# A change to a kernel

A Trainium2 kernel in raw Bass. Each change is traced through the code before it is run; then its result is given, and at the end why.

## The inputs

From the reference program:

~~~python
D_MODEL = 1024
BATCH = 1
SEQ = 512
DEPTH = 1
CHUNK = 64
N_META = 16
D_MIX = D_MODEL
HEAD_DIM = 64
LRU_WIDTH = D_MIX // 4
LRU_HEADS = LRU_WIDTH // HEAD_DIM
CONV_A = 4
LRU_C = 8.0
FOX_WIDTH = D_MIX // 2
FOX_HEADS = FOX_WIDTH // HEAD_DIM
Q_BLOCK = 128
RWKV_WIDTH = D_MIX - LRU_WIDTH - FOX_WIDTH
RWKV_HEADS = RWKV_WIDTH // HEAD_DIM
W_RANK = 64
A_RANK = 64
G_RANK = 128
V_RANK = 32
GN_EPS = 64e-5
A_COLS = 2 * LRU_WIDTH
B_COLS = 3 * FOX_WIDTH + FOX_HEADS
C_COLS = 3 * RWKV_WIDTH + W_RANK + A_RANK + G_RANK
D_IN = A_COLS + B_COLS + C_COLS
C_SPLITS = (RWKV_WIDTH, 2 * RWKV_WIDTH, 3 * RWKV_WIDTH, 3 * RWKV_WIDTH + W_RANK, 3 * RWKV_WIDTH + W_RANK + A_RANK)
D_FF = 2816
CONV_F = 3
EPS = 1e-6
DEPTH_2 = 2
GRID_W = 64
CTX_LEN = 256
A_Q_HEADS = 8
A_KV_HEADS = 2
A_GROUP = A_Q_HEADS // A_KV_HEADS
A_WINDOW = 128
A_BLOCK = 128
B_HEADS = 4
NA_ROWS = 8
NA_COLS = 16
C_CHANNELS = 256
C_CONV_WIDTH = 31
A_Q_W = A_Q_HEADS * HEAD_DIM
A_KV_W = A_KV_HEADS * HEAD_DIM
def setup_inputs(seed=0):
    out = dict(first_inputs(seed))
    for name, value in second_inputs(seed + 1).items():
        if name != "x":
            out[name + "_2"] = value
    return out
def setup_inputs(seed=0):
    import zlib
    import numpy as np
    out = dict(_drawn_inputs(seed))
    spreads = {}
    factors = {'lru_gate_a_b': 29.652,
     'lru_gate_x_b': 8.0,
     'rwkv_w_up': 8.0,
     'rwkv_ln_b': 5.088,
     'ctx_2': 7.267,
     'c_ctx_2': 2.995,
     'b_mod_2': 8.0,
     'a_sink_2': 42.024,
     'nat_bias_2': 64.0,
     'conv_b_2': 8.0,
     'conv_ln_g_2': 22.104,
     'conv_ln_b_2': 53.144}
    for name, (base, spread) in spreads.items():
        noise = np.random.default_rng([zlib.crc32(name.encode()), seed]).standard_normal(out[name].shape)
        drawn = base * np.exp(spread * noise) if base else spread * noise
        out[name] = jnp.asarray(drawn.astype(out[name].dtype))
    for name, factor in factors.items():
        out[name] = (out[name] * factor).astype(out[name].dtype)
    return out
~~~

## The kernel

This version passes the check below. Parts that the changes do not touch are left out, as marked.

~~~python
import collections
from contextlib import ExitStack
import numpy as np
import concourse.bass as bass
from concourse import mybir
F32 = mybir.dt.float32
ALU = mybir.AluOpType
ACT = mybir.ActivationFunctionType
AX = mybir.AxisListType
P = 128
D = 1024
KD = D // P
SEQ = 512
N_META = 16
T1 = SEQ + N_META
HALF1 = T1 // 2
HD = 64
BANK = 512
NEG = -1e30
LRU_W = 256
FOX_W = 512
FOX_HEADS = FOX_W // HD
# ... lines 23 to 27 left out
NCH = T1 // CH
CPT = P // CH
EXP_HALF = float(np.exp(-0.5))
GN_EPS = 64e-5
RMS_EPS = 1e-6
CTX = 256
T2 = SEQ + CTX
NT2 = T2 // P
NTL = SEQ // P
LAYERS = 2
# ... lines 38 to 40 left out
N_EXP = 16
CAP_L = 2 * SEQ // N_EXP
CAP_C = 2 * CTX // N_EXP
# ... lines 44 to 50 left out
BIAS_ROWS = 2 * GRID_H - 1
BIAS_PAD = 128
RING = 8
LENT = (3, 7)
CHUNK = 2048
def constants():
    p = np.arange(P)
    f = np.float32
    parts = {}
    parts["ident"] = np.eye(P)
# ... lines 61 to 66 stand in the diff
    upper_in = same & (p[:, None] <= p[None, :])
    lower = same & (p[:, None] > p[None, :])
    parts["mask_u"] = np.concatenate([-1.0 * upper, 1.0 * upper], 1)
    parts["mask_o"] = np.concatenate([-1.0 * upper_in, 1.0 * upper_in], 1)
    parts["mask_l"] = -1.0 * lower
    parts["chunk_of"] = (p[:, None] // CH == np.arange(CPT)[None, :])
    parts["eye_head"] = (p[:, None] % HD == np.arange(HD)[None, :])
    parts["scan_keep"] = np.broadcast_to(np.arange(T1) % CH != 0, (P, T1))
    first_only = len(parts)
    parts["iota"] = np.broadcast_to(np.arange(CAP_L), (P, CAP_L))
    parts["token"] = p[:, None] + P * np.arange(NT2)[None, :]
    parts["low_half"] = (p[:, None] % HD) // CAP_C
    parts["band"] = np.concatenate([np.where(p[None, :] >= p[:, None], 0, -NEG), np.zeros((P, P + CTX)),
# ... lines 80 to 105 left out
        at, n = {}, 0
# ... lines 107 to 122 left out
    at, n = {}, 0
    for name in names:
        at[name] = n
# ... lines 126 to 137 left out
        self.sem, self.base = sem, 0
    def of(self, n):
        return self.base + n
    def close(self, n):
        self.base += n
class Steps:
    def __init__(self, eng, sem):
        self.eng, self.sem, self.n = eng, sem, 0
# ... lines 146 to 148 left out
    def free(self, ins):
        ins.then_inc(self.sem, 1)
        self.n += 1
# ... lines 152 to 156 left out
class Stream:
# ... lines 158 to 164 left out
        self.ahead, self.loads = [], None
        self.freed_by = {}
        self.before, self.turn = [], []
# ... lines 168 to 187 left out
    def issue(self, sp):
        for dst, src in self.ahead:
            sp.dma_start(dst, src).then_inc(self.loads, 16)
# ... lines 191 to 206 left out
    out, at = [], 0
# ... lines 208 to 220 left out
        def _(pe):
            for i, g in enumerate(groups):
                for n in g.get("needs", ()):
                    k.stream.wait(pe, n)
                if "after" in g:
                    pe.wait_ge(*g["after"])
                if i >= places:
                    before = i - places
                    free = free_v if before % 2 == 0 else free_s
                    pe.wait_ge(free.sem, free.of(turn(before)))
                for out, lhsT, rhs, start, stop in g.get("mm", ()):
                    mm = pe.matmul(out, lhsT, rhs, start=start, stop=stop, skip_group_check=True)
                for out, src, n in g.get("tr", ()):
                    mm = pe.transpose(out, src, k.c("ident")[0:n, 0:n])
                mm.then_inc(ready.sem, 1)
                for n in g.get("last", ()):
                    k.stream.freed(n, ready.sem, ready.of(i + 1))
        @block.vector
        def _(dve):
            steps = k.steps(dve, "v")
            if beside:
                beside[0](dve, steps)
            for i in range(0, len(groups), 2):
                dve.wait_ge(ready.sem, ready.of(i + 1))
                finish(steps, free_v.sem, evacuate(k, "v", i, steps))
            dve.wait_ge(free_v.sem, free_v.of((len(groups) + 1) // 2))
        @block.scalar
        def _(act):
            steps = k.steps(act, "s")
            if beside:
                beside[1](act, steps)
            for i in range(1, len(groups), 2):
                act.wait_ge(ready.sem, ready.of(i + 1))
                finish(steps, free_s.sem, evacuate(k, "s", i, steps))
            if len(groups) > 1:
                act.wait_ge(free_s.sem, free_s.of(len(groups) // 2))
        @block.sync
        def _(sp):
            k.stream.issue(sp)
# ... lines 260 to 269 left out
def copy_out(k, who, out, src, scale=None, bias=None):
    nc = k.nc
    if who == "v":
# ... lines 273 to 276 left out
        if scale is None:
            return nc.vector.tensor_scalar(out, src, bias, None, ALU.add)
        return nc.vector.tensor_scalar(out, src, scale, bias, ALU.mult, ALU.add)
# ... lines 280 to 282 left out
    if bias is not None:
        kw["bias"] = bias
    return nc.scalar.activation(out, src, ACT.Identity, **kw)
def load(k, pairs):
    loads = k.sig["load"]
    with k.nc.Block() as block:
        @block.sync
        def _(sp):
            for dst, src in pairs:
                sp.dma_start(dst, src).then_inc(loads.sem, 16)
# ... lines 293 to 305 stand in the diff
        for c in range(0, KD, 4):
            bank = len(groups) % 8
            groups.append(dict(places=8, tr=[(k.ps[0:P, bank, j * P:j * P + n], src[:, (c + j) * P:(c + j + 1) * P], n)
                                             for j in range(4)]))
            todo.append((bank, c, n, at, which))
    def take(k, who, i, steps):
        bank, c, n, at, which = todo[i]
        return [copy_out(k, who, dst[:, c + j, at:at + n], k.ps[:, bank, j * P:j * P + n],
                         scale(which, c + j), bias(which, c + j) if bias else None) for j in range(4)]
# ... lines 315 to 339 left out
        l, at = batch // 2, n * (batch % 2)
        dst = k.mod[:, l, at:at + n, :].rearrange("p (j b) w -> p j b w", b=2)
        src = bank[:, 2 * P:2 * P + 64].rearrange("p (b j w) -> p j b w", b=2, w=2)[:, 0:self.BATCH]
        add = k.b_mod[:, l, at:at + n].rearrange("p (j b) -> p j b", b=2).unsqueeze(3).to_broadcast([P, self.BATCH, 2, 2])
        return dve.tensor_tensor(dst, src, add, ALU.add)
PROB = 2 * T2
def attention(k, pairs, prob, before=None):
# ... lines 347 to 350 left out
    N = len(pairs)
    NB = len(prob)
    with ExitStack() as ctx:
        sb = k.alloc(ctx)
# ... lines 355 to 358 left out
        S = [k.psf[:, 2 * BANK * h:2 * BANK * (h + 1)] for h in range(2)]
# ... lines 360 to 364 left out
        with nc.Block() as block:
# ... lines 366 to 464 left out
            def _(act):
# ... lines 466 to 487 left out
                act.wait_ge(pt_ready.sem, pt_ready.of(N))
            @block.sync
            def _(sp):
                k.stream.issue(sp)
# ... lines 492 to 497 left out
def rms_scale(k, jobs):
    nc = k.nc
    squared, rooted, meant = k.sig["squared"], k.sig["rooted"], k.sig["meant"]
    with ExitStack() as ctx:
        sb = k.alloc(ctx)
        junk = sb("junk", [P, 2, D])
        ssq = sb("ssq", [P, 8])
        root = sb("root", [P, 8])
        with nc.Block() as block:
            @block.scalar
            def _(act):
                def root_of(i):
                    n = jobs[i][2]
                    act.wait_ge(meant.sem, meant.of(i + 1))
                    act.activation(root[0:n, i:i + 1], ssq[0:n, i:i + 1], ACT.Sqrt).then_inc(rooted.sem, 1)
                for i, (x, out, n, gain, res) in enumerate(jobs):
                    if i >= 2:
                        act.wait_ge(squared.sem, squared.of(i - 1))
                    act.activation(junk[0:n, i % 2, :], x, ACT.Square,
                                   accum_out=ssq[0:n, i:i + 1]).then_inc(squared.sem, 1)
                    if i >= 1:
                        root_of(i - 1)
                root_of(len(jobs) - 1)
            @block.vector
            def _(dve):
                steps = k.steps(dve, "v")
                def scale(i):
                    x, out, n, gain, res = jobs[i]
                    dve.wait_ge(rooted.sem, rooted.of(i + 1))
                    steps(dve.reciprocal(root[0:n, i:i + 1], root[0:n, i:i + 1]))
                    if gain is None:
                        steps.free(dve.tensor_scalar(out, x, root[0:n, i:i + 1], None, ALU.mult))
                    else:
                        steps(dve.scalar_tensor_tensor(out, x, root[0:n, i:i + 1], gain, ALU.mult, ALU.mult))
                        steps.free(dve.tensor_tensor(res, out, res, ALU.add))
                for i, (x, out, n, gain, res) in enumerate(jobs):
                    dve.wait_ge(squared.sem, squared.of(i + 1))
                    dve.tensor_scalar(ssq[0:n, i:i + 1], ssq[0:n, i:i + 1], 1.0 / D, RMS_EPS, ALU.mult,
                                      ALU.add).then_inc(meant.sem, 1)
                    if i >= 1:
                        scale(i - 1)
                scale(len(jobs) - 1)
                steps.join()
            @block.sync
            def _(sp):
                k.stream.issue(sp)
    for s in (squared, rooted, meant):
        s.close(len(jobs))
def halves(ap):
    return ap.rearrange("p (h t) -> p h t", h=2)
def first_block(k):
    nc = k.nc
    stream, c1 = k.stream, k.c1
    with ExitStack() as outer:
        hT = k.hT
        with ExitStack() as ctx:
            sb = k.alloc(ctx)
            OT = sb("OT", [P, 2, T1])
            mixed = sb("mixed", [P, 9, 2, T1])
            xt = k.h1
            flat = xt[:, :, :].rearrange("p t d -> p (t d)")
            forget = flat[0:FOX_HEADS, NT2 * D - T1:NT2 * D]
# ... lines 560 to 585 stand in the diff
        sb = k.alloc(ctx)
        Wend = sb("Wend", [P, 2, NCH])
        with ExitStack() as inner:
            mixer_inputs(k, k.alloc(inner), hT, OT, G, bonusT, kap, bet, kti, rho, bend, kend, vv, Wend, forget)
# ... lines 590 to 596 stand in the diff
def places_of_tokens():
    return [(0, N_META)] + [(N_META + P * j, P) for j in range(NTL)]
def mixer_inputs(k, sb, hT, OT, G, bonusT, kap, bet, kti, rho, bend, kend, vv, Wend, forget):
    nc, c1, c, stream = k.nc, k.c1, k.c, k.stream
    ps = k.ps
    sg_ = k.sig
    ready, taken = sg_["product"], sg_["taken_s"]
    shifted, activated, summed, read_s, read_v = (sg_[n] for n in ("tokens_shifted", "low", "made", "moved", "taken_v"))
    decays, exps, squares, crossed = (sg_[n] for n in ("fine", "fin2", "meant", "meant2"))
    conved, forgot, logged, scaled, tanhed, doubled, rooted, mixed = (sg_[n] for n in (
        "conved", "forgot", "logged", "scaled", "tanhed", "doubled", "rooted", "lru_done"))
    spilled = k.spilled
    pc = sb("pc", [P, 8, T1 + 1])
    t1 = sb("t1", [P, 6, T1])
    cum = sb("cum", [P, 2, T1])[:, :, :]
    logs = sb("logs", [FOX_HEADS, 2, T1])
    stage = sb("stage", [P, STAGES, T1])
# ... lines 614 to 617 left out
    flat = k.h1[:, :, :].rearrange("p t d -> p (t d)")
    PAD = 3
    ya, u, rg, ig = (flat[:, 2 * T1 * i:2 * T1 * (i + 1)].rearrange("p (g t) -> p g t", g=2) for i in range(4))
    at = 8 * T1
# ... lines 622 to 640 left out
    with nc.Block() as block:
        @block.tensor
        def _(pe):
            def project(i):
# ... lines 645 to 650 left out
                if kind == "v":
                    at, m = tokens[j]
                    s = stream.slot(n).rearrange("p (k c) -> p k c", k=KD)
                    for c_ in range(KD):
                        mm = pe.matmul(ps[0:m, bank, 0:256], hT[:, c_, at:at + m], s[:, c_, :], start=c_ == 0, stop=c_ == KD - 1,
                                       skip_group_check=True)
# ... lines 657 to 666 left out
            def product(j, lhsT, rhs):
# ... lines 668 to 674 left out
                for h in range(2):
                    mm = pe.matmul(ps[:, bank + h, 0:HALF1], lhsT, rhs[:, h * HALF1:(h + 1) * HALF1], start=True, stop=True,
                                   skip_group_check=True)
# ... lines 678 to 705 left out
        def _(act):
            steps = k.steps(act, "s")
            def evacuate(i):
# ... lines 709 to 720 left out
                else:
                    m = i - FIRST_STORE
                    if m >= STAGES:
                        s = spilled[m % STAGES]
                        act.wait_ge(s.sem, s.of(16 * (m // STAGES)))
# ... lines 726 to 732 left out
            def read(j, out, func, **kw):
                act.wait_ge(summed.sem, summed.of(j + 1))
                act.activation(halves(out), small(j), func, **kw).then_inc(read_s.sem, 1)
# ... lines 736 to 738 left out
            for i in range(len(jobs)):
# ... lines 740 to 757 left out
                elif i == 5:
                    act.wait_ge(decays.sem, decays.of(3))
                    act.activation(kap, sg, ACT.Exp, scale=-EXP_HALF).then_inc(exps.sem, 1)
                    act.activation(kend, bend, ACT.Exp, scale=-EXP_HALF).then_inc(exps.sem, 1)
# ... lines 762 to 780 left out
                elif i == 20:
                    act.wait_ge(doubled.sem, doubled.of(1))
                    act.activation(w, w, ACT.Sqrt).then_inc(rooted.sem, 1)
            act.wait_ge(rooted.sem, rooted.of(1))
            act.wait_ge(taken.sem, taken.of(len(jobs)))
        @block.vector
        def _(dve):
# ... lines 788 to 861 left out
            for g in range(2):
                dve.wait_ge(summed.sem, summed.of(8 + g + 1))
                dve.tensor_tensor(halves(bonusT[:, g, :]), small(8 + g), halves(vv[:, g, :]), ALU.mult).then_inc(read_v.sem, 1)
# ... lines 865 to 880 left out
            dve.wait_ge(rooted.sem, rooted.of(1))
# ... lines 882 to 886 left out
            dve.tensor_tensor(ig, w, ya, ALU.mult).then_inc(mixed.sem, 1)
            dve.wait_ge(mixed.sem, mixed.of(1))
        @block.gpsimd
        def _(pool):
            def store(m):
                i = FIRST_STORE + m
                n, j, kind, x = jobs[i]
                pool.wait_ge(taken.sem, taken.of(i + 1))
                if kind == "v":
                    t, at = tokens[j][1], SPILL_V + j * FOX_W + 256 * x
                    y = pool.dma_start(k.spill[0:t, at:at + 256], stage[0:t, m % STAGES, 0:256])
                else:
                    at = (SPILL_Q if kind == "q" else SPILL_K) + x * T1
                    y = pool.dma_start(k.spill[:, at:at + T1], stage[:, m % STAGES, :])
                y.then_inc(spilled[m % STAGES].sem, 16)
            for m in range(STORES):
# ... lines 903 to 908 stand in the diff
    for s in (ready, taken):
# ... lines 910 to 916 stand in the diff
    read_s.close(12)
    decays.close(3)
# ... lines 919 to 925 stand in the diff
    NT = NTL + 1
    ns = [P] * NTL + [N_META]
    m = k.h1[:, :, :].rearrange("p a c -> p (a c)")[:, 0:5 * H * P].rearrange("p (a h t) -> p a h t", a=5, h=H)
    q = sb("pw", [P, 3, H, P])
    tkn = sb("tok", [P, 4, RW])
    w = sb("tk", [P, 3, RW])
# ... lines 932 to 939 left out
    made, moved, lifted, widened = (k.sig[n] for n in ("made", "moved", "lifted", "widened"))
    chained, stepped, written = (k.sig[n] for n in ("chained", "stepped", "out_taken"))
    multiplied, collected = k.sig["multiplied"], k.sig["collected"]
    MADE, CHAIN, OUT, MOD = 0, 4, 6, 7
    def steps_of(t):
        n, it = ns[t], t % 2
# ... lines 946 to 958 left out
        def grams(kinds):
            def pe2(pe):
                for a, (l, r) in enumerate(kinds):
                    for p in range(2):
                        for g in range(2):
                            col = ((a % 2) * 2 + g) * P
                            mm = pe.matmul(ps[0:n, 2 * (a // 2) + p, col:col + n], hp(l, g, p), hp(r, g, p), start=True, stop=True,
                                           skip_group_check=True)
# ... lines 967 to 981 left out
        def mm4(bank, lhs, rhs):
            def f(pe):
                for h in range(H):
                    mm = pe.matmul(ps[0:n, bank, h * P:h * P + n], lhs[0:n, h, 0:n], rhs[0:n, h, 0:n], start=True, stop=True,
                                   skip_group_check=True)
# ... lines 987 to 1062 left out
    S = len(lists[0])
    at = lambda t, s: S * t + s + 1
# ... lines 1065 to 1074 left out
    copied, folded = k.sig["copied"], k.sig["folded"]
    with nc.Block() as block:
        @block.tensor
        def _(pe):
            def stage(t, s):
                if s >= 1:
                    pe.wait_ge(moved.sem, moved.of(at(t, s - 1)))
                    pe.wait_ge(lifted.sem, lifted.of(at_act(t, s - 1)))
                elif t >= 1:
                    pe.wait_ge(moved.sem, moved.of(at(t - 1, S - 1)))
                    pe.wait_ge(lifted.sem, lifted.of(at_act(t - 1, S - 1)))
# ... lines 1086 to 1088 left out
            def link(i):
# ... lines 1090 to 1092 left out
                if ch == 0:
                    pe.wait_ge(moved.sem, moved.of(at(t, S - 1)))
                    pe.wait_ge(lifted.sem, lifted.of(at_act(t, S - 1)))
# ... lines 1096 to 1110 left out
                if i + 1 in (CPT * (t + 1), NCH):
                    mm.then_inc(k.sig["out"].sem, 1)
            for n, (t, s, i) in enumerate(slots):
# ... lines 1114 to 1118 left out
                if batch < BATCHES and j < BATCH:
                    chunk = BATCH * batch + j
                    if chunk == 0:
                        pe.wait_ge(copied.sem, copied.of(1))
                    elif j == 0:
                        pe.wait_ge(collected.sem, collected.of(batch))
                    modulation.multiply(pe, chunk, ps[:, MOD, :]).then_inc(multiplied.sem, 1)
                    k.stream.freed(modulation.chunks[chunk], multiplied.sem, multiplied.of(chunk + 1))
                elif batch < BATCHES:
                    pe.wait_ge(copied.sem, copied.of(batch + 2))
                    modulation.fold(pe, rows, ps[:, MOD, :]).then_inc(folded.sem, 1)
        @block.vector
        def _(dve):
# ... lines 1132 to 1136 left out
            for n, (t, s, i) in enumerate(slots):
                if t is not None:
# ... lines 1139 to 1141 left out
                    steps.tell(moved.sem)
                if i is not None:
# ... lines 1144 to 1148 left out
                    if i + 1 in (CPT * (u + 1), NCH):
                        m_ = ns[u]
                        dve.wait_ge(k.sig["out"].sem, k.sig["out"].of(u + 1))
# ... lines 1152 to 1154 left out
                if batch < BATCHES and j == BATCH:
                    dve.wait_ge(folded.sem, folded.of(batch + 1))
                    modulation.collect(dve, batch, ps[:, MOD, :]).then_inc(collected.sem, 1)
            dve.wait_ge(written.sem, written.of(NT))
            dve.wait_ge(collected.sem, collected.of(BATCHES))
        @block.scalar
        def _(act):
            steps = k.steps(act, "s")
            def expand(t):
                n = ns[t]
                if t >= 1:
                    act.wait_ge(made.sem, made.of(at(t - 1, S - 1)))
                act.wait_ge(moved.sem, moved.of(at(t, 0)))
# ... lines 1168 to 1173 left out
            steps.tell(copied.sem)
            for n, (t, s, i) in enumerate(slots):
# ... lines 1176 to 1181 left out
                if batch < BATCHES and j == BATCH - 1:
# ... lines 1183 to 1185 left out
                    act.copy(rows[:, :], ps[:, MOD, 0:2 * P]).then_inc(copied.sem, 1)
                if t is not None and s == 0:
                    expand(t)
            act.wait_ge(copied.sem, copied.of(BATCHES + 1))
        @block.sync
        def _(sp):
# ... lines 1192 to 1197 stand in the diff
    widened.close(NT)
    chained.close(NCH - 1)
    stepped.close(NCH)
    for x in (written, k.sig["out"]):
        x.close(NT)
    multiplied.close(BATCH * BATCHES)
# ... lines 1204 to 1280 stand in the diff
    steps(dve.reciprocal(w, w))
    steps(dve.tensor_tensor(tmp, tmp, w, ALU.mult))
    steps(dve.tensor_tensor(lnw, lnw, tmp, ALU.add))
def forgetting(k, qT, kT, v, decay, mixT):
    c = k.c
    place = places_of_tokens()
    def forbid(t):
        at, n = place[t]
        def work(dve, steps):
            x = decay[0:n, :, at:at + n]
            steps(dve.tensor_tensor(x, x, c("causal")[0:n, 0:n].unsqueeze(1).to_broadcast([n, FOX_HEADS, n]), ALU.add))
# ... lines 1292 to 1294 left out
        at, n = place[t]
# ... lines 1296 to 1306 left out
        sb = k.alloc(ctx)
        attention(k, pairs, [sb("prob", [P, PROB])[:, :] for _ in range(3)])
def mix_out(k, sb, mixT, OT, hT):
    nc, c, c1, ps, psf, stream = k.nc, k.c, k.c1, k.ps, k.psf, k.stream
# ... lines 1311 to 1321 left out
    eps = sb("eps", [P, 1])
    made, copied, taken, rooted, summed = (k.sig[n] for n in ("made", "low", "taken_v", "rooted", "added"))
    rescaled, normed, turned, moved_v, moved_s = (k.sig[n] for n in ("fine", "normed", "turned", "moved", "taken_s"))
    loads = k.sig["load"]
# ... lines 1326 to 1334 left out
    with nc.Block() as block:
        @block.tensor
        def _(pe):
# ... lines 1338 to 1360 left out
            for half in range(2):
                for c_ in range(KD):
                    q = 32 * (c_ % 4)
                    mm = pe.matmul(ps[q:q + 32, 6 + half, :], lhs(c_, 0, 32), weights(half, c_), start=c_ < 4, stop=c_ >= 4,
                                   skip_group_check=True)
            mm.then_inc(made.sem, 1)
            pe.wait_ge(copied.sem, copied.of(1))
            for half in range(2):
                mm = pe.matmul(ps[0:SEEN, 4 + half, :], c("fold")[:, N_META - SEEN:N_META], part[:, half, :], start=True, stop=True,
                               skip_group_check=True)
# ... lines 1371 to 1383 left out
        def _(act):
            steps = k.steps(act, "s")
            def root(which, e, src):
# ... lines 1387 to 1389 left out
                act.activation(q, q, ACT.Sqrt, scale=1.0 / D, bias=eps[0:n, :]).then_inc(rooted.sem, 1)
# ... lines 1391 to 1410 left out
            steps.tell(copied.sem)
# ... lines 1412 to 1456 left out
        def _(sp):
            stream.issue(sp)
# ... lines 1459 to 1471 left out
def feed_down(k, sb, actT):
    nc, c, ps, psf, stream = k.nc, k.c, k.ps, k.psf, k.stream
# ... lines 1474 to 1480 left out
    eps = sb("eps", [P, 2])
# ... lines 1482 to 1485 left out
    ready, done, taken, rooted, meant, rooted2 = (k.sig[n] for n in ("product", "made", "taken_v", "rooted", "meant2", "rooted2"))
    shifted, normed, turned, moved_v, moved_s = (k.sig[n] for n in ("shifted", "normed", "turned", "moved", "taken_s"))
    loads = k.sig["load"]
# ... lines 1489 to 1495 left out
    with nc.Block() as block:
        @block.tensor
        def _(pe):
# ... lines 1499 to 1518 left out
            def moved(n):
# ... lines 1520 to 1547 left out
        def _(act):
            steps = k.steps(act, "s")
            def root(j):
# ... lines 1551 to 1554 left out
            def norm(t):
# ... lines 1556 to 1558 left out
                act.activation(u[:, t, :], y[:, t, :], ACT.Identity, scale=rstd[:, t:t + 1],
                               bias=shift[:, t:t + 1]).then_inc(normed.sem, 1)
# ... lines 1561 to 1636 left out
        def _(sp):
            stream.issue(sp)
# ... lines 1639 to 1644 left out
def feed_up(k, sb, hT, actT):
# ... lines 1646 to 1651 left out
    ready, copied, conved, gelued, mixed = (k.sig[x] for x in ("product", "taken_s", "fine", "low", "taken_v"))
    with nc.Block() as block:
        @block.tensor
        def _(pe):
            for j in range(FT):
                n = k.stream.take()
                k.stream.wait(pe, n)
                if j >= 2:
                    pe.wait_ge(copied.sem, copied.of(j - 1))
                for gv in range(2):
                    w = column_chunk(k, n, gv)
                    for c_ in range(KD):
                        for h in range(2):
                            mm = pe.matmul(k.ps[:, 4 * (j % 2) + 2 * gv + h, 0:HALF], w(c_),
                                           hT[:, c_, FIRST + h * HALF:FIRST + (h + 1) * HALF], start=c_ == 0, stop=c_ == KD - 1,
                                           skip_group_check=True)
                mm.then_inc(ready.sem, 1)
                k.stream.freed(n, ready.sem, ready.of(j + 1))
        @block.scalar
        def _(act):
            steps = k.steps(act, "s")
            def gelu(j):
                act.wait_ge(conved.sem, conved.of(j + 1))
                g = conv[:, j % 2, 0, :]
                act.activation(g, g, ACT.Gelu_apprx_tanh).then_inc(gelued.sem, 1)
            for j in range(FT):
                act.wait_ge(ready.sem, ready.of(j + 1))
                if j >= 2:
                    act.wait_ge(conved.sem, conved.of(j - 1))
                for gv in range(2):
                    b = 4 * (j % 2) + 2 * gv
                    steps.free(act.copy(halves(raw[:, j % 2, gv, :]), k.ps[:, b:b + 2, 0:HALF]))
                steps.tell(copied.sem)
                if j >= 1:
                    gelu(j - 1)
            gelu(FT - 1)
            act.wait_ge(gelued.sem, gelued.of(FT))
# ... lines 1689 to 1715 left out
        def _(sp):
            k.stream.issue(sp)
# ... lines 1718 to 1723 left out
        sb = k.alloc(ctx)
        const2, cols2 = k.const2, k.cols2
        at = {n: (const2, v) for n, v in CONSTS[2][1].items()}
        first, k.at = k.c, at
# ... lines 1728 to 1741 left out
    ready, taken, meant, rooted = sg["product"], sg["taken_v"], sg["meant"], sg["rooted"]
    meant2, rooted2, normed, made, moved = sg["meant2"], sg["rooted2"], sg["normed"], sg["made"], sg["moved"]
# ... lines 1744 to 1753 left out
        sb = k.alloc(ctx)
# ... lines 1755 to 1869 left out
                def _(pool):
                    for t in range(nt):
                        pool.wait_ge(normed.sem, normed.of(t + 1))
                        pool.dma_start(keep[P * t:P * t + P, :], u[:, t, :]).then_inc(sg["kept"].sem, 16)
            @block.sync
            def _(sp):
                k.stream.issue(sp)
                if store is not None:
                    for t in range(nt):
                        sp.wait_ge(normed.sem, normed.of(t + 1))
                        sp.dma_start(store(t), x[:, t, :]).then_inc(stored.sem, 16)
                    sp.wait_ge(stored.sem, stored.of(16 * nt))
# ... lines 1882 to 1897 left out
    ready, totalled, meant, rooted, normed, stored, loads = (sg[n] for n in ("product", "squared", "meant", "rooted", "normed", "stored", "load"))
    with ExitStack() as ctx:
        sb = k.alloc(ctx)
        mean = sb("mean", [P, nt])
        rstd = sb("rstd", [P, nt])
        eps = sb("eps", [P, 1])
# ... lines 1904 to 1906 left out
            def _(pe):
                for t in range(nt):
                    for half in range(2):
                        bank = k.ps[:, 2 * t + half, :]
                        pe.matmul(bank, k.c("ident"), total[:, t, half * BANK:(half + 1) * BANK], start=True, stop=False,
                                  skip_group_check=True)
                        mm = placed(pe, t, half, bank)
                    mm.then_inc(ready.sem, 1)
            @block.scalar
            def _(act):
                steps = k.steps(act, "s")
                steps(act.activation(eps[:, :], k.one, ACT.Identity, scale=LN_EPS))
                for t in range(nt + 1):
                    if t < nt:
                        act.wait_ge(ready.sem, ready.of(t + 1))
                        act.activation(x[:, t, :], sum_of(t), ACT.Identity, accum_out=mean[:, t:t + 1]).then_inc(totalled.sem, 1)
                    if t >= 1:
                        r = rstd[:, t - 1:t]
                        act.wait_ge(meant.sem, meant.of(t))
                        steps(act.activation(x[:, t - 1, :], sum_of(t - 1), ACT.Square, bias=mean[:, t - 1:t], accum_out=r))
                        act.activation(r, r, ACT.Sqrt, scale=1.0 / D, bias=eps[:, :]).then_inc(rooted.sem, 1)
            @block.vector
            def _(dve):
                steps = k.steps(dve, "v")
                dve.wait_ge(loads.sem, loads.of(32))
                for t in range(nt + 1):
                    if t < nt:
                        m = mean[:, t:t + 1]
                        dve.wait_ge(totalled.sem, totalled.of(t + 1))
                        dve.tensor_scalar(m, m, -1.0 / D, None, ALU.mult).then_inc(meant.sem, 1)
                    if t >= 1:
                        s = t - 1
                        r, y = rstd[:, s:s + 1], x[:, s, :]
                        dve.wait_ge(rooted.sem, rooted.of(s + 1))
                        steps(dve.reciprocal(r, r))
                        steps(dve.scalar_tensor_tensor(y, sum_of(s), mean[:, s:s + 1], gb[:, 0, :], ALU.add, ALU.mult))
                        dve.scalar_tensor_tensor(y, y, r, gb[:, 1, :], ALU.mult, ALU.add).then_inc(normed.sem, 1)
                dve.wait_ge(normed.sem, normed.of(nt))
            @block.sync
            def _(sp):
                k.stream.issue(sp)
                for t in range(nt):
                    sp.wait_ge(normed.sem, normed.of(t + 1))
                    sp.dma_start(k.out[0, P * t:P * t + P, :], x[:, t, :]).then_inc(stored.sem, 16)
                sp.wait_ge(stored.sem, stored.of(16 * nt))
# ... lines 1952 to 1956 left out
    made, moved, loads = k.sig["made"], k.sig["moved"], k.sig["load"]
# ... lines 1958 to 1963 left out
        def _(sp):
            for i in range(2):
                sp.dma_start(gb[:, i, :], k.dram["rows2"][l, i].partition_broadcast(P)).then_inc(loads.sem, 16)
            k.stream.issue(sp)
            sp.wait_ge(loads.sem, loads.of(32))
        @block.vector
        def _(dve):
            steps = k.steps(dve, "v")
            for i, (w, c_) in enumerate(todo):
                if i >= 2:
                    dve.wait_ge(made.sem, made.of(i - 1))
                gate = mod[:, 2 * KD + c_:2 * KD + c_ + 4, w:w + 1].to_broadcast([P, 4, P])
                dve.tensor_tensor(diag[:, i % 2, :, :], c("ident").unsqueeze(1).to_broadcast([P, 4, P]), gate,
                                  ALU.mult).then_inc(moved.sem, 1)
            for i, (w, c_) in enumerate(todo):
                dve.wait_ge(made.sem, made.of(i + 1))
                steps.free(dve.tensor_copy(grow[:, w, c_ * P:(c_ + 4) * P], k.ps[:, i, :]))
            steps.join()
        @block.tensor
        def _(pe):
            for i in range(len(todo)):
                pe.wait_ge(moved.sem, moved.of(i + 1))
                pe.matmul(k.ps[:, i, :], c("ones"), diag[:, i % 2, :, :].rearrange("p a q -> p (a q)"), start=True,
                          stop=True).then_inc(made.sem, 1)
# ... lines 1988 to 1991 left out
def layer(k, l, x, mod, a, b):
# ... lines 1993 to 1998 left out
    with ExitStack() as outer:
        z = k.alloc(outer)("z", [P, 2, conv_width(nq)])
        with ExitStack() as inner:
# ... lines 2002 to 2011 left out
            NB = 4
# ... lines 2013 to 2060 left out
    ps, psf = k.ps, k.psf
    ready, taken, loads = k.sig["product"], k.sig["taken_s"], k.sig["load"]
# ... lines 2063 to 2072 left out
    scale = -HD ** -0.5
# ... lines 2074 to 2238 left out
        def _(sp):
            stream.issue(sp)
# ... lines 2241 to 2251 left out
    for half in range(2):
# ... lines 2253 to 2318 left out
def experts(k, sb, l, x, mod, ntq, moe, u, uT):
    nc, c, c2 = k.nc, k.c, k.c2
    ps, psf = k.ps, k.psf
    stream = k.stream
    PAIRS = N_EXP // 2
    C = int(ntq > NTL)
    PARTS = 1 + C
    G = C
# ... lines 2327 to 2371 left out
    with nc.Block() as block:
        @block.tensor
        def _(pe):
# ... lines 2375 to 2458 left out
            def scatter(n):
                for i in range(N_SC):
# ... lines 2461 to 2463 left out
                    pe.matmul(ps[:, MISC + half, :], gtL[:, n % 2, t, :], yeL[:, half * BANK:(half + 1) * BANK], start=True, stop=True,
                              skip_group_check=True).then_inc(scat.sem, 1)
# ... lines 2466 to 2674 left out
        def _(sp):
            stream.issue(sp)
# ... lines 2677 to 2692 left out
    def placed(pe, t, half, bank):
        if t < NTL:
            return pe.matmul(bank, gtL[:, gate_place(LAST), t, :], yeL[:, half * BANK:(half + 1) * BANK], start=False, stop=True,
                             skip_group_check=True)
        return pe.matmul(bank, gtC[:, t - NTL, half, :], yeC[:, :], start=False, stop=True, skip_group_check=True)
    return placed
def route(k, sb, spare, uT, aff, pos, ntq, x, mod, moe, growL, growC):
    nc, c, c2 = k.nc, k.c, k.c2
    made, moved, low = k.sig["made"], k.sig["moved"], k.sig["low"]
    ps = k.ps
    nx = sb("nx", [P, NT2])
    affT, work, one = (x[0:N_EXP, 0:T2] for x in spare[0:3])
# ... lines 2705 to 2713 left out
    parts = [(0, SEQ, CAP_L)] + ([(SEQ, CTX, CAP_C)] if ntq > NTL else [])
    r = c2("router", 0, KD * 32).rearrange("p (k e) -> p k e", k=KD)
    halved, part = k.sig["halved"], spare[4]
    half = ntq * P // 2
    with nc.Block() as block:
        @block.tensor
        def _(pe):
# ... lines 2721 to 2731 left out
            for i in range(len(row_jobs)):
                pe.wait_ge(row_diag.sem, row_diag.of(i + 1))
                out = row_of(i)[1]
                pe.matmul(out, c("ones")[:, 0:out.shape[0]], diag[:, i % 2, :, :].rearrange("p a q -> p (a q)"), start=True,
                          stop=True, skip_group_check=True).then_inc(row_made.sem, 1)
            pe.wait_ge(moved.sem, moved.of(1))
# ... lines 2738 to 2740 left out
            pe.wait_ge(moved.sem, moved.of(2))
# ... lines 2742 to 2746 left out
        def _(act):
            steps = k.steps(act, "s")
            for i, (w, h) in enumerate(row_jobs):
                if i == 1:
                    act.wait_ge(made.sem, made.of(1))
                    act.copy(part[:, 0:half], ps[:, 0, 0:half]).then_inc(halved.sem, 1)
# ... lines 2753 to 2774 left out
        def _(dve):
# ... lines 2776 to 2789 left out
            steps.tell(moved.sem)
# ... lines 2791 to 2803 left out
            dve.sem_inc(moved.sem, 1)
# ... lines 2805 to 2807 left out
        def _(sp):
            k.stream.issue(sp)
# ... lines 2810 to 2815 left out
SIGNALS = ["product", "taken_v", "taken_s", "load", "squared", "rooted", "meant", "meant2", "rooted2", "shifted", "normed", "scores", "row_max", "exp", "probs",
# ... lines 2817 to 2821 left out
    at = RING + sum(LENT[:l])
# ... lines 2823 to 2828 left out
        for l, at in enumerate(moe_at):
# ... lines 2830 to 2837 left out
    out, at = [], 0
# ... lines 2839 to 2842 left out
def program(nc, dram, out):
    k = Kernel()
    k.nc, k.dram, k.out = nc, dram, out
    with ExitStack() as ctx:
        k.ctx = ctx
        k.uid = 0
        def alloc(scope):
            def sb(name, shape, dt=F32):
                k.uid += 1
                return scope.enter_context(nc.sbuf_tensor(f"{name}_{k.uid}", shape, dt))
            return sb
        k.alloc = alloc
        sb = alloc(ctx)
        k.ps = ctx.enter_context(nc.psum_tensor("ps", [P, 8, BANK], F32))
        k.psf = k.ps[:, :, :].rearrange("p b c -> p (b c)")
        k.sig = {n: Signal(ctx.enter_context(nc.semaphore(n))) for n in SIGNALS}
        done = {w: Steps(None, ctx.enter_context(nc.semaphore("steps_" + w))) for w in ("v", "s", "g")}
        def steps(eng, who):
            done[who].eng = eng
            return done[who]
        k.steps = steps
# ... lines 2864 to 2870 left out
            chunks += w2[l * LAYER_CHUNKS:(l + 1) * LAYER_CHUNKS]
            k.moe_at.append(len(chunks))
            chunks += [dram["w_exp"][l, pair, j] for pair in range(N_EXP // 2) for j in range(PAIR_CHUNKS)]
        slots = slot_order(len(chunks), k.whole_ring, k.moe_at)
        k.stream = Stream(ring, loaded, chunks, slots)
        k.stream.limit = k.whole_ring
# ... lines 2877 to 2882 stand in the diff
        k.b_mod = sb("b_mod", [P, LAYERS, 6 * KD])
        k.mod = sb("mod", [P, LAYERS, 6 * KD, 2])
        const = sb("const", [P, CONSTS[0][0].shape[1]])
        k.h1 = sb("h1", [P, NT2, D])
        n_cond, n_const1, n_const2 = KD * Modulation.WIDE, CONSTS[1][0].shape[1], CONSTS[2][0].shape[1]
        cond, const1, cols1, hT = parts_of(n_cond, n_const1, NP1, KD * T1)
        const2, cols2, tokens = parts_of(n_const2, LAYERS * NP2, NT2 * D)
        both = sb("both", [P, max(hT.stop, tokens.stop)])
        k.cond = both[:, cond].rearrange("p (k c) -> p k c", k=KD)
        const1, cols1 = both[:, const1], both[:, cols1]
        k.hT = both[:, hT].rearrange("p (k t) -> p k t", k=KD)
        k.const2, k.cols2 = both[:, const2], both[:, cols2].rearrange("p (l c) -> p l c", l=LAYERS)
        k.tokens_a = both[:, tokens]
        at = {**{n: (const, x) for n, x in CONSTS[0][1].items()}, **{n: (const1, x) for n, x in CONSTS[1][1].items()}}
# ... lines 2897 to 2899 left out
        k.one = const[:, CONSTS[0][1]["ones"][0]:CONSTS[0][1]["ones"][0] + 1]
# ... lines 2901 to 2927 left out
def lay_out(i):
# ... lines 2929 to 2972 left out
    bias = np.zeros((LAYERS, 4, BIAS_ROWS + 1, BIAS_PAD), f)
# ... lines 2974 to 2992 left out
~~~

## The check

Each version is built for the chip and then run in the instruction-level simulator with its race detector on. The run must end, and the outputs must be finite and agree with the reference within bounds. A version can fail by a data race, a semaphore race, a deadlock, NaN or inf, wrong values, a read of memory that it has not written, or a refusal by the build. The simulator fills memory that was never written with NaN and refuses most reads of bytes that still belong to an earlier tile.

## Change 1, to the kernel above

~~~diff
--- before.py
+++ after.py
@@ -61,6 +61,7 @@
     parts["ones"] = np.ones((P, P))
     parts["fold"] = p[:, None] % 32 == np.arange(32)[None, :]
     parts["head_ones"] = (p[:, None] // HD == p[None, :] // HD)
+    parts["head_mean"] = (p[:, None] % 32 // 16 == p[None, :] // HD) / 16
     parts["causal"] = np.where(p[None, :] <= p[:, None], 0, -NEG)
     same = p[:, None] // CH == p[None, :] // CH
     upper = same & (p[:, None] < p[None, :])
@@ -293,13 +294,6 @@
             k.stream.issue(sp)
             sp.wait_ge(loads.sem, loads.of(16 * len(pairs)))
     loads.close(16 * len(pairs))
-def arrive(k, n):
-    loads = k.sig["load"]
-    with k.nc.Block() as block:
-        @block.sync
-        def _(sp):
-            sp.wait_ge(loads.sem, loads.of(16 * n))
-    loads.close(16 * n)
 def to_channels(k, tiles, dst, scale, bias=None):
     groups, todo = [], []
     for src, n, at, which in tiles:
@@ -560,26 +554,25 @@
             rms_scale(k, [(xt[0:N_META, NTL, :], xt[0:N_META, NTL, :], N_META, None, None)] +
                       [(xt[:, j, :], xt[:, j, :], P, None, None) for j in range(NTL)])
             to_channels(k, token_tiles(xt, xt[0:N_META, NTL, :]), hT, lambda w, c: c1("norm_mix_pre", c))
-            delta_rule(k, hT, OT, mixed, forget)
+            decay = flat[:, 0:FOX_HEADS * T1].rearrange("p (h t) -> p h t", h=FOX_HEADS)
+            delta_rule(k, hT, OT, mixed, forget, flat[:, 0:FOX_HEADS * T1])
             k.stream.limit = len(k.stream.chunks)
             mixT = mixed[:, 0:3, :, :].rearrange("p a g t -> p (a g) t")
             v = mixed[:, 3:6, :, :].rearrange("p a g t -> p (a g t)")[:, 0:5 * FOX_W].rearrange("p (t c) -> p t c", t=5)
-            decay = flat[:, 0:FOX_HEADS * T1].rearrange("p (h t) -> p h t", h=FOX_HEADS)
             at = SPILL_K + 3 * T1
             k.stream.ahead = [(hT[:, KD - 1, :], k.spill[:, at:at + T1]),
                               (mixT[:, 0:2, :].rearrange("p g t -> p (g t)"), k.spill[:, 0:2 * T1]),
                               (v[0:N_META, 0, :], k.spill[0:N_META, SPILL_V:SPILL_V + FOX_W]),
                               (v[:, 1:5, :].rearrange("p t c -> p (t c)"), k.spill[:, SPILL_V + FOX_W:SPILL_V + 5 * FOX_W])]
             with ExitStack() as scope:
-                group_norm(k, k.alloc(scope), OT, mixed[:, 8], mixed[:, 7], forget, decay)
-            arrive(k, 5)
+                group_norm(k, k.alloc(scope), OT, mixed[:, 8], mixed[:, 7])
             forgetting(k, hT[:, 0:4, :], hT[:, 4:8, :], v, decay, mixT)
             mix_out(k, sb, mixT, OT, hT)
         feed_forward(k, hT)
 def column_chunk(k, n, j):
     s = k.stream.slot(n).rearrange("p (k c) -> p k c", k=KD)
     return lambda c: s[:, c, j * P:(j + 1) * P]
-def delta_rule(k, hT, OT, mixed, forget):
+def delta_rule(k, hT, OT, mixed, forget, decay):
     nc = k.nc
     kap, bet, kti, rho, bend, kend, vv, G, bonusT = (mixed[:, i] for i in range(9))
     with ExitStack() as ctx:
@@ -590,7 +583,7 @@
         k.stream.ahead = [(hT[:, 0:KD - 1, :].rearrange("p k t -> p (k t)"), k.spill[:, SPILL_Q:SPILL_K + 3 * T1])]
         modulation = Modulation(k)
         with ExitStack() as scope:
-            delta_tiles(k, k.alloc(scope), OT, kap, bet, kti, rho, bend, kend, vv, Wend, modulation)
+            delta_tiles(k, k.alloc(scope), OT, kap, bet, kti, rho, bend, kend, vv, Wend, modulation, decay)
 SPILL_Q, SPILL_K, SPILL_V = 2 * T1, 6 * T1, 10 * T1
 N_SPILL = SPILL_V + 5 * FOX_W
 STAGES = 4
@@ -903,6 +896,7 @@
                 store(m)
             pool.wait_ge(mixed.sem, mixed.of(1))
             pool.dma_start(k.spill[:, 0:2 * T1], flat[:, 6 * T1:8 * T1]).then_inc(spilled[STAGES].sem, 16)
+            pool.dma_start(k.forget_rows.rearrange("(h t) -> h t", h=FOX_HEADS), forget).then_inc(spilled[STAGES].sem, 16)
         @block.sync
         def _(sp):
             stream.issue(sp)
@@ -910,7 +904,7 @@
         s.close(len(jobs))
     for s in range(STAGES):
         spilled[s].close(16 * len(range(s, STORES, STAGES)))
-    spilled[STAGES].close(16)
+    spilled[STAGES].close(32)
     for s in (shifted, activated, read_v, logged, tanhed):
         s.close(2)
     summed.close(14)
@@ -919,7 +913,7 @@
     exps.close(4)
     for s in (squares, crossed, conved, forgot, scaled, doubled, rooted, mixed):
         s.close(1)
-def delta_tiles(k, sb, OT, kap, bet, kti, rho, bend, kend, vv, Wend, modulation):
+def delta_tiles(k, sb, OT, kap, bet, kti, rho, bend, kend, vv, Wend, modulation, decay):
     nc, c = k.nc, k.c
     ps = k.ps
     H = RW_HEADS
@@ -1192,6 +1186,8 @@
             for x in k.spilled:
                 sp.wait_ge(x.sem, x.of(0))
             k.stream.issue(sp)
+            sp.wait_ge(made.sem, made.of(at(NT - 1, S - 2)))
+            sp.dma_start(decay, k.forget_rows.partition_broadcast(P)).then_inc(k.sig["load"].sem, 16)
     for x in (made, moved):
         x.close(S * NT)
     lifted.close(len(shared))
@@ -1204,77 +1200,71 @@
     copied.close(BATCHES + 1)
     for x in (folded, collected):
         x.close(BATCHES)
-def group_norm(k, sb, OT, bonusT, G, forget, decay):
+def group_norm(k, sb, OT, bonusT, G):
     nc, c, c1, ps = k.nc, k.c, k.c1, k.ps
     sq = sb("sq", [P, 2, T1])
-    eps = sb("eps", [P, 1])
-    made, moved, spread, copied, rooted = (k.sig[n] for n in ("made", "moved", "product", "taken_s", "rooted"))
-    N = 2 * FOX_HEADS
-    def sums(g):
+    eps = sb("eps", [P, 2])
+    root = sb("root", [P, HALF1])
+    made, moved, rooted, turned_over, spread, loads = (k.sig[n] for n in ("made", "moved", "rooted", "fine", "product", "load"))
+    SUMS = 4
+    def spread_sums(g):
         return ps[:, 2 * g:2 * g + 2, 0:HALF1]
     with nc.Block() as block:
         @block.tensor
         def _(pe):
-            def head_sums(src, g):
+            for g in range(2):
                 for h in range(2):
-                    mm = pe.matmul(ps[:, 2 * g + h, 0:HALF1], c("head_ones"), src[:, g, h * HALF1:(h + 1) * HALF1], start=True,
+                    mm = pe.matmul(ps[:, 2 * g + h, 0:HALF1], c("head_ones"), OT[:, g, h * HALF1:(h + 1) * HALF1], start=True,
                                    stop=True, skip_group_check=True)
                 mm.then_inc(made.sem, 1)
-            def broadcast(i):
-                h, half = i // 2, i % 2
-                if i >= 4:
-                    pe.wait_ge(copied.sem, copied.of(i - 3))
-                sel = c("ident")[0:FOX_HEADS, h:h + 1].to_broadcast([FOX_HEADS, P])
-                pe.matmul(ps[:, 4 + i % 4, 0:HALF1], sel, forget[:, half * HALF1:(half + 1) * HALF1], start=True,
-                          stop=True).then_inc(spread.sem, 1)
-            for g in range(2):
-                head_sums(OT, g)
-            for i in range(4):
-                broadcast(i)
             for g in range(2):
                 pe.wait_ge(moved.sem, moved.of(g + 1))
-                head_sums(sq, g)
-            for i in range(4, N):
-                broadcast(i)
+                for h in range(2):
+                    b = 32 * (2 * g + h)
+                    mm = pe.matmul(ps[b:b + 32, SUMS, 0:HALF1], c("head_ones")[:, 0:P:4], sq[:, g, h * HALF1:(h + 1) * HALF1],
+                                   start=True, stop=True, skip_group_check=True)
+            mm.then_inc(made.sem, 1)
+            pe.wait_ge(turned_over.sem, turned_over.of(1))
+            for g in range(2):
+                for h in range(2):
+                    b = slice(32 * (2 * g + h), 32 * (2 * g + h) + 32)
+                    mm = pe.matmul(ps[:, 2 * g + h, 0:HALF1], c("head_mean")[b, :], root[b, :], start=True, stop=True,
+                                   skip_group_check=True)
+                mm.then_inc(spread.sem, 1)
         @block.scalar
         def _(act):
-            def copy(i):
-                h, half = i // 2, i % 2
-                act.wait_ge(spread.sem, spread.of(i + 1))
-                act.copy(decay[:, h, half * HALF1:(half + 1) * HALF1], ps[:, 4 + i % 4, 0:HALF1]).then_inc(copied.sem, 1)
-            for i in range(4):
-                copy(i)
+            steps = k.steps(act, "s")
+            steps(act.activation(eps[:, 1:2], k.one, ACT.Sqrt))
             act.wait_ge(moved.sem, moved.of(2))
-            for g in range(2):
-                act.wait_ge(made.sem, made.of(3 + g))
-                act.activation(halves(sq[:, g, :]), sums(g), ACT.Sqrt, scale=1.0 / HD, bias=eps[:, :]).then_inc(rooted.sem, 1)
-            for i in range(4, N):
-                copy(i)
-            act.wait_ge(copied.sem, copied.of(N))
+            act.wait_ge(made.sem, made.of(3))
+            act.activation(root[:, :], ps[:, SUMS, 0:HALF1], ACT.Sqrt, scale=1.0 / HD, bias=eps[:, 0:1]).then_inc(rooted.sem, 1)
         @block.vector
         def _(dve):
             steps = k.steps(dve, "v")
-            steps.free(dve.memset(eps[:, :], GN_EPS))
+            steps.free(dve.memset(eps[:, 0:1], GN_EPS))
             for g in range(2):
                 x = OT[:, g, :]
                 dve.wait_ge(made.sem, made.of(g + 1))
-                steps(dve.scalar_tensor_tensor(halves(x), sums(g), -1.0 / HD, halves(x), ALU.mult, ALU.add))
+                steps(dve.scalar_tensor_tensor(halves(x), spread_sums(g), -1.0 / HD, halves(x), ALU.mult, ALU.add))
                 dve.tensor_tensor(sq[:, g, :], x, x, ALU.mult).then_inc(moved.sem, 1)
+            dve.wait_ge(rooted.sem, rooted.of(1))
+            dve.reciprocal(root[:, :], root[:, :]).then_inc(turned_over.sem, 1)
             for g in range(2):
-                x, y = OT[:, g, :], sq[:, g, :]
-                dve.wait_ge(rooted.sem, rooted.of(g + 1))
-                steps(dve.reciprocal(y, y))
-                steps(dve.tensor_tensor(x, x, y, ALU.mult))
+                x = OT[:, g, :]
+                dve.wait_ge(spread.sem, spread.of(g + 1))
+                steps(dve.tensor_tensor(halves(x), halves(x), spread_sums(g), ALU.mult))
                 steps(dve.scalar_tensor_tensor(x, x, c1("rwkv_ln_w", g), bonusT[:, g, :], ALU.mult, ALU.add))
                 steps(dve.scalar_tensor_tensor(x, x, c1("rwkv_ln_b", g), G[:, g, :], ALU.add, ALU.mult))
         @block.sync
         def _(sp):
             k.stream.issue(sp)
-    made.close(4)
-    for s in (moved, rooted):
+            sp.wait_ge(loads.sem, loads.of(96))
+    loads.close(96)
+    made.close(3)
+    for s in (moved, spread):
         s.close(2)
-    for s in (spread, copied):
-        s.close(N)
+    for s in (rooted, turned_over):
+        s.close(1)
 def log1p_fix(dve, steps, z, w, lnw, tmp):
     steps(dve.tensor_scalar(tmp, w, -1.0, None, ALU.add))
     steps(dve.tensor_tensor(tmp, z, tmp, ALU.subtract))
@@ -2877,6 +2867,7 @@
         k.stream.loads = k.sig["load"].sem
         k.spill = nc.dram_tensor("spill", (P, N_SPILL), F32).ap()
         k.spilled = [Signal(ctx.enter_context(nc.semaphore(f"spilled{i}"))) for i in range(STAGES + 1)]
+        k.forget_rows = nc.dram_tensor("forget_rows", (FOX_HEADS * T1,), F32).ap()
         k.rows = nc.dram_tensor("token_rows", (T2, D), F32).ap()
         k.sums = nc.dram_tensor("token_sums", (T2, D), F32).ap()
         k.back = [Signal(ctx.enter_context(nc.semaphore(f"back{t}"))) for t in range(NT2)]
~~~

### Trace

1. The hunks in order.
- `constants`: new `head_mean`, [128,128], next to `head_ones`. The resident `const` tensors can grow by 512 bytes a partition.
- `arrive`: helper removed. It waited on `load` and closed it.
- `first_block`: `decay` is named earlier, as columns 0:8*T1 of `k.h1`, and goes to `delta_rule`. `arrive(k, 5)` is gone.
- `delta_rule` and `delta_tiles`: new argument `decay`.
- `mixer_inputs`: a second pool DMA, `forget` to `k.forget_rows`. `spilled[STAGES]` closes at 32.
- `delta_tiles`, sync: a wait on `made`, then a broadcast DMA from `forget_rows` into `decay`, with 16 on `load`.
- `group_norm`: the PE broadcasts of `forget` are dropped. Sums of squares are compressed into PSUM bank 4, rooted and inverted in `root`, and spread through banks 0 to 3. Signals `made`, `moved`, `rooted`, `fine`, `product` and `load` are used, with new closes.
- `program`: new DRAM tensor `forget_rows`, 8*528 = 4224 floats.

2. Constant. The comparison is parenthesised before `/ 16`. For row p and column q the entry is 1/16 when `(p % 32) // 16 == q // 64`. It is inserted before `first_only = len(parts)`. The selection of names for `CONSTS` is left out, so its place there cannot be shown, but `head_ones`, its neighbour, is found by `c("head_ones")` in the same function.

3. Numeric path. Is the compressed sum the right one? `c("head_ones")[:, 0:P:4]` takes columns 0, 4, ..., 124. Column j of the result is channel 4j, whose head is j // 16. For g=1, h=0, b=64: rows 64 to 79 hold the first head's sum and rows 80 to 95 the second's. `head_mean[64:96]` gives rows 64 to 79 weight 1/16 for outputs 0 to 63, and the other 16 rows likewise for outputs 64 to 127. Sixteen equal values at 1/16 return the inverse root. The operation is mean of squares, plus eps, root and reciprocal, as before, so the value agrees up to fp32 rounding.

4. Operand legality. The first small matmuls use K=128, M=32, output partitions b = 0, 32, 64, 96 and N=264. The Trainium skill's TensorE page puts column tiles at exactly those starts. The second set uses K=32 with `head_mean[b]` and `root[b]` both starting at b, hence matching row tiles. Do different row tiles share a bank, which the PSUM page warns can collide? The outputs are `ps[:, 2 * g + h, ...]`, banks 0, 1, 2 and 3, one row tile each. The first set shares bank 4 but in distinct quadrants, and `start=True` clears only the bank in the written quadrant. No partial sum is lost.

5. `group_norm` ordering. PE first writes banks 0,1 (`made` 1), then banks 2,3 (`made` 2). DVE after `made.of(1)` subtracts the mean in place from OT[:,0], waits through `steps`, writes sq[:,0] and raises `moved` to 1. The same follows for g=1. PE reads sq[:,g] after `moved.of(g + 1)` and ends bank 4 with `made` 3. ACT waits for `moved.of(2)` and `made.of(3)`, so `eps[:, 0:1]`, set by a DVE memset before the first `steps` wait, is ready. It reads all 128 rows of bank 4, all four quadrants being written. DVE inverts `root` after `rooted.of(1)`, and PE reads it after `turned_over.of(1)`.

6. Are banks 0 to 3 reused too early? DVE's reads as mean sums come before `moved` 2, and PE waited for that before `turned_over`. On the second pass DVE reads banks 0,1 at `spread.of(1)` while PE may write banks 2,3: different banks. Each DVE multiply has one PSUM input. ACT's `eps[:, 1:2]` and DVE's `eps[:, 0:1]` are disjoint, and `k.one` is an old constant. Closed.

7. Closes. `made` gets 2+1 = 3, `moved` 2, `spread` 2, `rooted` 1, `turned_over` 1. Every count matches its close.

8. `load`. The sync of `delta_tiles` issues one `ahead` DMA (16), then the decay DMA (16). `group_norm` issues four (64). The sum is 96 and the wait is for 96, so no intermediate value is trusted, as the DMA page demands. The old 80 was five without decay. The DMA targets in `group_norm`'s block are `mixed[:, 0:6]` and hT, while its compute uses `mixed[:, 7]`, `mixed[:, 8]` and OT. `attention` starts after the block, so `decay` has landed before `forbid` touches it.

9. DRAM round trip. `forget` is [8,528] and goes to rows h of 528 floats; `partition_broadcast(P)` reads 4224 floats per partition, matching `decay[p,h,t]`. Could the read meet unwritten DRAM? `spilled[STAGES]` receives 16+16 and closes at 32. Sync in `delta_tiles` runs `sp.wait_ge(x.sem, x.of(0))` for every `k.spilled`, now base 32, before the read. Both pool DMAs have landed by then, so the load sees the data.

10. Is `forget` complete when pool sends it? Pool waits for `mixed.of(1)`, raised by DVE's last multiply. The lines that write `forget` are left out. The scratch's `forgot` signal and the DVE order before that multiply are consistent with a finished row, but this is not proved by a printed line.

11. Overlap in `k.h1`. `forget` sits at columns 5616 to 6144, outside `decay` 0 to 4224. The spill source 6*T1:8*T1 is 3168 to 4224, inside `decay`, and its DMA is ended by the wait in step 9. `m` is `[:, 0:5 * H * P]`; with H=4 that is 0 to 2560, wholly inside `decay`. Does the broadcast overwrite live `m`?

12. The guard is `made.of(at(NT - 1, S - 2))`, with NT=5: S*4 + S-2 + 1 = 5S-1, the last but one PE stage of the last tile. At that point PE had waited on `moved` and `lifted` of stage S-3, so all earlier evacuations are over. Still open of the tiles' own work are the evacuation of stage S-2, PE's stage S-1, its evacuation, and the last links. Links of tile t-1 run among stages of tile t while `m` has no parity copy, so data kept for links is unlikely to live in `m`. `q`, `w` and `tkn` are separate tensors. Whether stage S-1 or the evacuation of S-2 names `m` stands in lines left out.

13. Deadlock. The `made` wait comes after `k.stream.issue(sp)`, and PE's stages do not depend on the decay load. No cycle.

14. Space. `root` adds 1056 bytes and `eps` 4 in a scope otherwise holding only `sq`, while the constant adds at most 512. The total cannot be formed.

15. Weighing. Every printed count, shape and order closes. The riskiest access is the decay DMA over `m`, guarded by `made.of(at(NT - 1, S - 2))`. The printed lines show no toucher of `m` past that point, though they cannot exclude one. If it fails, a data race there comes first. The forecast is a pass, with that race as the main alternative.

Verdict before the run: it passes the check (chance of passing: 69 in 100).

### Result

The version passed the check. It also gave the right result on a Trainium2 chip.

## Why change 1 passed

A near version failed with a semaphore race:

~~~text
SemaphoreRace: SP (I-3340) waits for semaphore $103 load >= 192, which can be met by SP (I-3250) (incremented it to 144), SP (I-3320) (incremented it to 160), SP (I-3321) (incremented it to 176), SP (I-3322) (incremented it to 192) and also by SP (I-3320) (incremented it to 160), SP (I-3321) (incremented it to 176), SP (I-3322) (incremented it to 192), SP (I-3323) (incremented it to 208): on hardware the wait may pass after either.
~~~

From that version to this one:

~~~diff
--- before.py
+++ after.py
@@ -1259,6 +1259,6 @@
         def _(sp):
             k.stream.issue(sp)
-            sp.wait_ge(loads.sem, loads.of(80))
-    loads.close(80)
+            sp.wait_ge(loads.sem, loads.of(96))
+    loads.close(96)
     made.close(3)
     for s in (moved, spread):
~~~

The place that could most easily have broken is the count on `load`. One semaphore now covers six DMAs: the one in `k.stream.ahead` issued in `delta_tiles`, the new broadcast `sp.dma_start(decay, k.forget_rows.partition_broadcast(P))`, and the four of the second `ahead` list, issued in `group_norm`. That makes 6 * 16 = 96. The passing kernel had five, matched by `arrive(k, 5)`, which waited for and closed 80. `sp.wait_ge(loads.sem, loads.of(96))` with `loads.close(96)` keeps the new sum right.

The near version differs only in having 80 in both lines. Its message fits a base of 112: 112 + 80 = 192, while the six DMAs take the count to 208. The increment to 144 by I-3250 is likely the decay broadcast, and I-3320 to I-3323 are likely the four loads. The message says 192 can be met with I-3323 missing or with I-3250 missing. The DMA page states the rule behind it: DMAs in flight on one semaphore finish independently, and a value short of the full count does not tell which bytes landed. Nothing orders I-3250 and I-3323 against each other, so only the full sum is safe here.

The overwrite of `m` by `decay` is ordered by `made.of(at(NT - 1, S - 2))`. The race detector found nothing there, though the stages' operands are left out.

The trace in hindsight. The forecast was right. Step 8 decided it: it counted 16 + 16 + 64 = 96 and set that against the wait, which is exactly where the near version fails. Steps 2, 10 and 12 rested on left-out lines: where the constant is placed, whether `forget` is complete when pool sends it, and whether `m` is touched after the `made` wait. Step 12's remark on links of an earlier tile was partly a guess, since the slot order is not printed. The simulator run shows no race or wrong value at these places, and the chip run gave the right result. Step 14's open space total is settled by the build.

To carry over. When a change adds a DMA to a semaphore that other DMAs share across several blocks, recount every increment since the last close and check that the close equals the full sum, and that the wait does too unless each increment it leaves out is ordered after the wait or after the increments it counts.
